# A change to a kernel

A Trainium2 kernel in raw Bass. Each change is traced through the code before it is run; then its result is given, and at the end why.

## The inputs

From the reference program:

~~~python
D_MODEL = 1024
BATCH = 1
SEQ = 1024
DEPTH = 1
CHUNK = 64
HEAD_DIM = 64
NORM_EPS = 1e-6
SB_HEADS = 4
SB_BLOCK = 128
SWA_HEADS = 4
SWA_KV_HEADS = 2
SWA_GROUP = SWA_HEADS // SWA_KV_HEADS
SWA_WINDOW = 128
SWA_WINDOW_CHUNKS = SWA_WINDOW // CHUNK
GLA_HEADS = 4
GLA_DK = 64
GLA_DV = 128
GLA_GATE_RANK = 16
GLA_GATE_TAU = 16.0
SB_W = SB_HEADS * HEAD_DIM
SWA_QW = SWA_HEADS * HEAD_DIM
SWA_KVW = SWA_KV_HEADS * HEAD_DIM
GLA_KW = GLA_HEADS * GLA_DK
GLA_VW = GLA_HEADS * GLA_DV
MIX_W = SB_W + SWA_QW + GLA_VW
IN_SPLITS = (SB_W, SB_W, SB_W, SWA_QW, SWA_KVW, SWA_KVW, GLA_KW, GLA_KW, GLA_VW, GLA_VW, GLA_GATE_RANK)
IN_W = sum(IN_SPLITS)
PEER_HEADS = 8
PEER_KEYS = 128
PEER_EXPERTS = PEER_KEYS * PEER_KEYS
PEER_DQ = 256
PEER_TOPK = 16
PEER_TOKEN_BLOCK = 128
kernel_name = "hybrid_sb_swa_gla_peer_trunk"
F32 = jnp.float32
_drawn_inputs = setup_inputs
def setup_inputs(seed: int = 0) -> dict:
    key = jax.random.key(seed)
    ks = jax.random.split(key, 20)
    n = jax.random.normal
    L, D = DEPTH, D_MODEL
    return {
        "x": n(ks[0], (BATCH, SEQ, D), F32),
        "c": n(ks[1], (BATCH, D), F32),
        "w_ada": n(ks[2], (L, D, 6 * D), F32) * (0.3 * D ** -0.5),
        "b_ada": n(ks[3], (L, 6 * D), F32) * 0.01,
        "g_norm_mix": 1.0 + 0.02 * n(ks[4], (L, D), F32),
        "w_in": n(ks[5], (L, D, IN_W), F32) * D ** -0.5,
        "g_q": 1.0 + 0.02 * n(ks[6], (L, HEAD_DIM), F32),
        "g_k": 1.0 + 0.02 * n(ks[7], (L, HEAD_DIM), F32),
        "sinks": 0.5 * n(ks[8], (L, SWA_HEADS), F32),
        "w_gla_a": n(ks[9], (L, GLA_GATE_RANK, GLA_KW), F32) * GLA_GATE_RANK ** -0.5,
        "b_gla_a": 0.01 * n(ks[10], (L, GLA_KW), F32),
        "g_mix_out": 1.0 + 0.02 * n(ks[11], (L, MIX_W), F32),
        "w_out": n(ks[12], (L, MIX_W, D), F32) * MIX_W ** -0.5,
        "g_norm_ffn": 1.0 + 0.02 * n(ks[13], (L, D), F32),
        "w_peer_q": n(ks[14], (L, D, PEER_HEADS * PEER_DQ), F32) * D ** -0.5,
        "peer_keys": n(ks[15], (L, 2, PEER_KEYS, PEER_DQ // 2), F32) * (PEER_DQ // 2) ** -0.5,
        "peer_u": n(ks[16], (L, PEER_EXPERTS, D), F32) * D ** -0.5,
        "peer_v": n(ks[17], (L, PEER_EXPERTS, D), F32),
    }
def setup_inputs(seed=0):
    import zlib
    import numpy as np
    out = dict(_drawn_inputs(seed))
    spreads = {}
    factors = {'b_ada': 3.414,
     'g_norm_mix': 6.988,
     'g_q': 8.0,
     'g_k': 8.0,
     'sinks': 8.0,
     'w_gla_a': 3.623,
     'b_gla_a': 64.0,
     'g_mix_out': 21.594,
     'g_norm_ffn': 26.198}
    for name, (base, spread) in spreads.items():
        noise = np.random.default_rng([zlib.crc32(name.encode()), seed]).standard_normal(out[name].shape)
        drawn = base * np.exp(spread * noise) if base else spread * noise
        out[name] = __import__('jax').numpy.asarray(drawn.astype(out[name].dtype))
    for name, factor in factors.items():
        out[name] = (out[name] * factor).astype(out[name].dtype)
    return out
~~~

## The kernel

This version passes the check below. Parts that the changes do not touch are left out, as marked.

~~~python
from contextlib import ExitStack
import numpy as np
import concourse.bass as bass
from concourse import mybir
F32 = mybir.dt.float32
F32R = mybir.dt.float32r
BF16 = mybir.dt.bfloat16
U32 = mybir.dt.uint32
ALU = mybir.AluOpType
ACT = mybir.ActivationFunctionType
AX = mybir.AxisListType
LINE = 512
P = 128
T = 1024
NT = T // P
D = 1024
KD = D // P
HALF = 512
EPS = 1e-6
HD = 64
H = 4
DV = 128
# ... lines 23 to 25 left out
TAU = 16.0
# ... lines 27 to 32 left out
TMW = 256
# ... lines 34 to 37 left out
NA = 4
NB_TILES = NT - NA
TA = NA * P
TBD = NB_TILES * P
# ... lines 42 to 44 left out
        self.eng, self.sem, self.n = eng, sem, 0
# ... lines 46 to 59 left out
def allocators(nc, ctx):
    def sb(name, shape, dt=F32):
        return ctx.enter_context(nc.sbuf_tensor(name, shape, dt, align_bytes=LINE if dt is F32R else 32))
    def ps(name, shape, dt=F32):
        return ctx.enter_context(nc.psum_tensor(name, shape, dt))
# ... lines 65 to 68 left out
class Norm:
    def __init__(self, nc, ctx, k, src, which, hi, lo, tag):
        sb, ps, sem = allocators(nc, ctx)
        self.nc, self.k, self.src, self.which, self.hi, self.lo = nc, k, src, which, hi, lo
# ... lines 73 to 80 left out
        self.turned = ps(tag + "turned", [P, 2, KD, P])
# ... lines 82 to 86 left out
    def columns(self, parts, n):
        per = NT // len(parts)
        return parts[n // per][:, :, n % per * P:(n % per + 1) * P]
    def load(self, sp, n):
        if n >= 4:
            sp.wait_ge(self.normed, n - 3)
        sp.dma_start(self.x[:, n % 4], self.src[n * P:(n + 1) * P, :]).then_inc(self.x_in[n % 4], 16)
    def deviation(self, act, n):
# ... lines 95 to 100 left out
        self.nc.scalar.activation(self.std[:, n:n + 1], self.ssq[:, n:n + 1], ACT.Sqrt, bias=self.eps[:, 0:1],
                                  scale=1.0 / D).then_inc(self.std_ready, 1)
    def split_high(self, act, n):
        act.wait_ge(self.full_ready, n + 1)
        self.nc.scalar.activation(self.columns(self.hi, n), self.full[:, n % 2], ACT.Copy).then_inc(self.hi_ready, 1)
# ... lines 106 to 125 left out
    def split_low(self, pool, n):
        pool.wait_ge(self.hi_ready, n + 1)
        self.nc.gpsimd.tensor_tensor(self.columns(self.lo, n), self.full[:, n % 2],
                                     self.columns(self.hi, n).bitcast(F32), ALU.subtract).then_inc(self.lo_ready, 1)
# ... lines 130 to 154 left out
def adaln_and_norm(nc, k, d, constants, hi, lo):
    with ExitStack() as ctx:
        sb, ps, sem = allocators(nc, ctx)
        norm = Norm(nc, ctx, k, d["x"], 0, (hi,), (lo,), "n1_")
        HJ = KD // 2
        BUF = 4
# ... lines 161 to 169 left out
        w_in = [sem(f"ada_w_in{b}") for b in range(BUF)]
        const_in, c_in, small_in, c_sig_ready, c_ready, row_ready, row_taken, vec = map(sem, (
# ... lines 172 to 253 left out
def project_in(nc, k, d, hi, lo, fm, tm, wide_row):
    with ExitStack() as ctx:
        sb, ps, sem = allocators(nc, ctx)
        raw = sb("w_in_raw", [P, 2, KD * TMW])
        whi = sb("w_in_hi", [P, 2, KD * TMW], F32R)
        wlo = sb("w_in_lo", [P, KD * TMW], F32R)
# ... lines 260 to 278 left out
        ada_used, row_ready, row_taken, vec, act_vec = map(sem, (
# ... lines 280 to 287 left out
        PAIRS = NTM // 2
# ... lines 289 to 325 left out
        with nc.Block(no_gpsimd_drain=True) as block:
# ... lines 327 to 352 left out
            def _(act):
# ... lines 354 to 357 left out
                def exponentials(g):
# ... lines 359 to 362 left out
                    nc.scalar.activation(decay[:, g].rearrange("p (t n) -> p t n", t=NT), ends, ACT.Exp,
                                         scale=1.0 / TAU).then_inc(e_ready, 1)
# ... lines 365 to 542 left out
def stick_breaking(nc, k, d, fm, tm, o, w_out, clear):
    HQ = NT // 2
    PAIRS = H // 2
    units = [(pair, half, j) for pair in range(PAIRS) for half in (1, 0) for j in range(HQ * half + HQ - 1, -1, -1)]
# ... lines 547 to 564 left out
    with ExitStack() as ctx:
        sb, ps, sem = allocators(nc, ctx)
# ... lines 567 to 583 left out
        with nc.Block(no_gpsimd_drain=True) as block:
# ... lines 585 to 720 left out
            def _(pool):
# ... lines 722 to 726 left out
                def scale(m, part):
# ... lines 728 to 767 left out
            def _(act):
# ... lines 769 to 778 left out
                for u in range(len(units)):
# ... lines 780 to 786 left out
                    if u == SQRT_AT:
                        act.wait_ge(eps_ready, 1)
                        act.wait_ge(summed, NT)
                        nc.scalar.activation(std[:, :, H:2 * H], ssq[:, :, H:2 * H], ACT.Sqrt, bias=eps[:, 0:1],
                                             scale=1.0 / HD)
                        nc.scalar.activation(std[:, :, 2 * H:], ssq[:, :, 2 * H:], ACT.Sqrt, bias=eps[:, 0:1],
                                             scale=1.0 / DV).then_inc(rooted, 1)
                        load_exp_and_ln(nc)
                act.wait_ge(head_summed, 2 * H - 1)
                nc.scalar.activation(std[:, :, 0:H], ssq[:, :, 0:H], ACT.Sqrt, bias=eps[:, 0:1],
                                     scale=1.0 / HD).then_inc(head_rooted, 1)
def sliding_window(nc, k, d, tm, o):
    W2 = 2 * P
    with ExitStack() as ctx:
        sb, ps, sem = allocators(nc, ctx)
# ... lines 802 to 814 left out
        raw = ps("sw_raw", [P, H, W2])
        turned = ps("sw_turned", [P, 2 * H, P])
# ... lines 817 to 941 left out
def gated_linear(nc, k, d, fm, tm, decays, o, clear):
    with ExitStack() as ctx:
        sb, ps, sem = allocators(nc, ctx)
# ... lines 945 to 961 left out
        gl_in, kend_ready, kt_ready, k_ready, upd_ready, state_ready, score_ready, att_ready, out_ready, out_taken, \
            zeroed, square_ready, ssq_ready, std_ready, rstd_ready, qk_steps = map(sem, (
# ... lines 964 to 968 left out
        with nc.Block() as block:
# ... lines 970 to 989 left out
            def _(pe):
# ... lines 991 to 1004 left out
                def scores(m):
# ... lines 1006 to 1012 left out
                    mm.then_inc(score_ready, 1)
# ... lines 1014 to 1042 left out
            def _(act):
                for g in range(2):
                    act.wait_ge(kt_ready, g + 1)
                    nc.scalar.activation(kend[:, :, g * P:(g + 1) * P], big[:, g].rearrange("p (t c) -> p t c", t=NT),
                                         ACT.Copy).then_inc(k_ready, 1)
                act.wait_ge(ssq_ready, NT)
                nc.scalar.activation(ssq[:], ssq[:], ACT.Sqrt, bias=eps[:, 0:1], scale=1.0 / HD).then_inc(std_ready, 1)
                for m in range(NT):
                    act.wait_ge(out_ready, m + 1)
                    nc.scalar.activation(o[:, m, 512:T].rearrange("p (g r c) -> p r g c", g=2, r=2), out, ACT.Copy).then_inc(out_taken, 1)
            @block.vector
            def _(dve):
# ... lines 1055 to 1079 left out
                for m in range(NT):
# ... lines 1081 to 1086 left out
                    dve.wait_ge(score_ready, m + 1)
# ... lines 1088 to 1091 left out
def split_in_place(nc, ctx, name, shape, side="left"):
    start = -(-nc.sbuf_base // LINE) * LINE
    raw = ctx.enter_context(nc.sbuf_tensor(name, shape, F32, side=side, align_bytes=LINE))
    low = nc.alloc_sbuf_tensor_at(name + "_low", shape, F32R, offset=nc.sbuf_top if side == "right" else start)
    return raw, low
# ... lines 1097 to 1100 left out
        sb, _, sem = allocators(nc, ctx)
# ... lines 1102 to 1113 left out
class OutWeights:
    def __init__(self, d, first, arrived):
        self.d, self.first, self.arrived = d, first, arrived
# ... lines 1117 to 1123 stand in the diff
        PIECES = 4
        KQ = KD // PIECES
        hi = sb("po_hi", [P, 2, KD, P], F32R)
# ... lines 1127 to 1139 stand in the diff
            = map(sem, ("po_turned_ready", "po_hi_ready", "po_lo_ready", "po_whi_ready", "po_wlo_ready", "po_y_ready",
                        "po_gated_ready", "po_x1_ready", "po_stored", "n2_ssq_ready", "n2_std_ready", "n2_rstd_ready",
                        "n2_normed", "n2_turned_ready", "n2_full_ready", "n2_hi_ready", "n2_lo_ready", "n2_eps_ready"))
        units = [(s, 2 * p + b) for p in range(NT // 2) for s in range(2) for b in range(2)]
        ends = [units.index((1, t)) for t in range(NT)]
        def rows(a, t):
            return a[t * P:(t + 1) * P, :]
        def columns(parts, t):
            return parts[t // NA][:, :, t % NA * P:(t % NA + 1) * P]
        def slot(t):
            return x[:, t % SLOTS]
        def blocks(t):
            return x[:, t % SLOTS].rearrange("p (k c) -> p k c", k=KD)
        with nc.Block(no_gpsimd_drain=True) as block:
            @block.sync
            def _(sp):
                w_out.load(sp, 1, raw[1])
                for t in range(NT):
# ... lines 1158 to 1164 stand in the diff
                    pool.wait_ge(x1_ready, ends[t] + 1)
                    pool.dma_start(rows(x1, t), o[:, t]).then_inc(stored, 16)
                def split_low(t):
                    pool.wait_ge(hi2_ready, t + 1)
# ... lines 1169 to 1178 stand in the diff
                def split_w(s, q):
# ... lines 1180 to 1186 stand in the diff
                        act.wait_ge(y_ready, ends[t - 2] + 1)
                    nc.scalar.activation(hi[:, t % 2], turned[:, t % 2], ACT.Copy).then_inc(hi_ready, 1)
                def deviation(t):
                    act.wait_ge(x1_ready, ends[t] + 1)
                    nc.scalar.activation(slot(t), o[:, t], ACT.Square, accum_out=ssq[:, t:t + 1]).then_inc(ssq_ready, 1)
                    act.wait_ge(ssq_ready, t + 1)
                    nc.scalar.activation(std[:, t:t + 1], ssq[:, t:t + 1], ACT.Sqrt, bias=eps[:, 0:1],
                                         scale=1.0 / D).then_inc(std_ready, 1)
                def modulated_high(t):
                    act.wait_ge(full_ready, t + 1)
                    nc.scalar.activation(columns(his, t), blocks(t), ACT.Copy).then_inc(hi2_ready, 1)
                split_w(0, 0)
                split_high(0)
                for q in range(1, PIECES):
                    split_w(0, q)
                split_high(1)
                for q in range(PIECES):
                    split_w(1, q)
                act.wait_ge(eps_ready, 1)
                for p in range(0, NT, 2):
# ... lines 1207 to 1212 stand in the diff
                        deviation(t)
                modulated_high(NT - 2)
                modulated_high(NT - 1)
            @block.vector
            def _(dve):
# ... lines 1218 to 1224 stand in the diff
                    if t >= 2:
                        dve.wait_ge(y_ready, ends[t - 2] + 1)
                    nc.vector.tensor_tensor(lo[:, t % 2], turned[:, t % 2], hi[:, t % 2].bitcast(F32),
                                            ALU.subtract).then_inc(lo_ready, 1)
                def residual(n):
                    s, t = units[n]
                    at = slice(s * HALF, (s + 1) * HALF)
                    dve.wait_ge(y_ready, n + 1)
                    nc.vector.tensor_tensor(o[:, t, at], y[:, n % 2], k.gate1[:, at], ALU.mult).then_inc(gated_ready, 1)
                    dve.wait_ge(gated_ready, n + 1)
                    dve.wait_ge(x_in[t % SLOTS], 16 * (t // SLOTS + 1))
                    nc.vector.tensor_tensor(o[:, t, at], o[:, t, at], x[:, t % SLOTS, at], ALU.add).then_inc(x1_ready, 1)
                def normalise(t):
                    dve.wait_ge(std_ready, t + 1)
                    nc.vector.reciprocal(rstd[:, t:t + 1], std[:, t:t + 1]).then_inc(rstd_ready, 1)
                    dve.wait_ge(rstd_ready, t + 1)
                    nc.vector.tensor_scalar(slot(t), o[:, t], rstd[:, t:t + 1], None, ALU.mult).then_inc(normed, 1)
# ... lines 1242 to 1248 stand in the diff
                split_w(0, 0)
                split_low(0)
                for q in range(1, PIECES):
                    split_w(0, q)
                split_low(1)
                for q in range(PIECES):
                    split_w(1, q)
                for p in range(0, NT, 2):
# ... lines 1257 to 1260 left out
                    for b in range(2):
                        residual(2 * p + 2 + b)
                        if p + b + 2 < NT:
                            split_low(p + b + 2)
# ... lines 1265 to 1270 stand in the diff
                    if t >= 2:
                        pe.wait_ge(lo_ready, t - 1)
                    for j in range(KD):
                        mm = nc.tensor.transpose(turned[:, t % 2, j], o[:, t, j * P:(j + 1) * P], k.ident[:])
# ... lines 1275 to 1284 stand in the diff
                for n, (s, t) in enumerate(units):
                    if s == 0:
                        pe.wait_ge(lo_ready, t + 1)
                    if n >= 2:
                        pe.wait_ge(gated_ready, n - 1)
# ... lines 1290 to 1296 stand in the diff
                    mm.then_inc(y_ready, 1)
                    if s == 0:
                        if t + 2 < NT:
                            turn(t + 2)
# ... lines 1301 to 1307 stand in the diff
    def __init__(self, nc, ctx, d, hi, lo, acts, tag, inputs):
        sb, ps, sem = allocators(nc, ctx)
        self.nc, self.src, self.hi, self.lo, self.acts = nc, d["peer_u"], hi, lo, acts
        self.u, self.uhi, self.ulo = inputs.u, inputs.uhi, inputs.ulo
        self.out = sb(tag + "act", [P, 2, TA])
        self.ps = ps(tag + "dots", [P, 2, TA])
# ... lines 1314 to 1317 left out
    def load(self, sp, n, c):
        src = self.src[n] if isinstance(n, int) else self.src[bass.ds(n, 1)].rearrange("a p k i -> (a p) k i")
        sp.dma_start(self.u[:, c], src).then_inc(self.u_in[c], 16)
    def load_first(self, sp):
        self.load(sp, 0, 0)
        self.load(sp, 1, 1)
    def load_and_store(self, sp, n, c, more):
        if more:
            sp.wait_ge(self.ulo_ready, n + 1)
            self.load(sp, n + 2, c)
# ... lines 1328 to 1333 left out
    def split_high(self, act, n, c, turn, first):
        act.wait_ge(self.u_in[c], 16 * turn + 16)
        if not first:
            act.wait_ge(self.dots_ready, n - 1)
        self.nc.scalar.activation(self.uhi[:, c], self.u[:, c], ACT.Copy).then_inc(self.uhi_ready, 1)
    def split_low(self, dve, n, c, first):
        dve.wait_ge(self.uhi_ready, n + 1)
        if not first:
            dve.wait_ge(self.dots_ready, n - 1)
        for kk in (slice(0, KD // 2), slice(KD // 2, KD)):
            last = self.nc.vector.scalar_tensor_tensor(self.ulo[:, c, kk], self.uhi[:, c, kk].bitcast(F32), -1.0,
                                                       self.u[:, c, kk], ALU.mult, ALU.add)
        last.then_inc(self.ulo_ready, 1)
# ... lines 1347 to 1350 left out
        for kk in range(KD):
# ... lines 1352 to 1355 left out
        for kk in range(KD):
# ... lines 1357 to 1359 left out
    def gelu(self, act, n, c, turn, first):
# ... lines 1361 to 1363 left out
        self.nc.scalar.activation(self.out[:, c], self.ps[:, c], ACT.Gelu).then_inc(self.gelu_ready, 1)
class ExpertInputs:
    def __init__(self, nc, ctx, d):
        sem = allocators(nc, ctx)[2]
        def sb(name, shape, dt=F32):
            return ctx.enter_context(nc.sbuf_tensor(name, shape, dt, side="right", align_bytes=LINE if dt is F32R else 32))
# ... lines 1370 to 1385 left out
    def high_u(self, act, c, turn):
        act.wait_ge(self.u_in[c], 16 * turn + 16)
        self.nc.scalar.activation(self.uhi[:, c], self.u[:, c], ACT.Copy).then_inc(self.uhi_ready, 1)
    def low_u(self, dve, n, c):
        dve.wait_ge(self.uhi_ready, n + 1)
        for kk in (slice(0, KD // 2), slice(KD // 2, KD)):
# ... lines 1392 to 1397 left out
class RouteInputs:
    def __init__(self, nc, ctx, d):
# ... lines 1400 to 1410 stand in the diff
    WIDE = ROWS * TOPK
    CAND = WIDE + (TOPK - ROWS) * SHORT
    assert all((a + 1) * (b + 1) > TOPK for a in range(ROWS, TOPK) for b in range(SHORT, TOPK))
    LOWEST = -3.0e38
# ... lines 1415 to 1420 stand in the diff
        dense_gate = sb("ro_dense_gate", [P, NB_TILES, P])
# ... lines 1422 to 1429 stand in the diff
        top = sb("ro_top", [P, 2, NT, TOPK])
        top_at = sb("ro_top_at", [P, 2, NT, TOPK], U32)
# ... lines 1432 to 1440 left out
        pick = sb("ro_pick", [P, NT, TOPK, TOPK], BF16)
        equal = sb("ro_equal", [P, PH * TOPK * TOPK])
# ... lines 1443 to 1452 stand in the diff
        gate_placed = [sem(f"ro_gate_placed{t}") for t in range(NB_TILES)]
        stream.stores = [(a, 16 * KEYS // 2) for a in ahead.stored]
        TAIL = range(PH * PER_HEAD, KEYS)
        with nc.Block(no_gpsimd_drain=True) as block:
            @block.sync
            def _(sp):
# ... lines 1459 to 1462 left out
                sp.wait_ge(lo_ready, 2)
                sp.dma_start(raw[:], d["w_peer_q"][1]).then_inc(w_in, 16)
                chunks(0)
                with sp.Fori(1, PH - 1) as h:
                    sp.wait_ge(lo_ready, 2 * h + 2)
                    sp.dma_start(raw[:], d["w_peer_q"][bass.ds(h + 1, 1)].rearrange("a p b k c -> (a p) b k c")).then_inc(w_in, 16)
# ... lines 1469 to 1479 left out
            def _(pool):
                elements = scratch[:].rearrange("a i t -> (a i t)").unsqueeze(1)
                places = dense_place[:].rearrange("p q t -> p (q t)")
                def split(h, p):
                    pool.wait_ge(hi_ready, 2 * h + p + 1)
                    nc.gpsimd.tensor_tensor(wlo[:, p], raw[:, p], whi[:, p].bitcast(F32),
                                            ALU.subtract).then_inc(lo_ready, 1)
                def place_gates(h):
# ... lines 1488 to 1491 left out
                    for q in range(TOPK * h, TOPK * h + TOPK):
                        for t in range(NB_TILES):
                            i = q * NB_TILES + t
                            nc.gpsimd.indirect_dma_start(
# ... lines 1496 to 1503 stand in the diff
                            split(h + 1, p)
                    if h:
# ... lines 1506 to 1508 left out
                    pool.wait_ge(gate_placed[t], 16 * P)
            @block.tensor
# ... lines 1511 to 1528 stand in the diff
                    pe.wait_ge(qT_ready, 2 * h + p + 1)
                    if not first or p:
                        pe.wait_ge(score_ready, 2 * h + p)
                    for t in range(NT):
                        mm = nc.tensor.matmul(s_ps[:, t], qT[:, p, t * P:(t + 1) * P], keys[:, p],
                                              start=True, stop=True)
                    mm.then_inc(s_ready, 1)
# ... lines 1536 to 1538 left out
                def head(h, first):
                    queries(h, 0, first)
                    if not first:
                        dots(h, 0, first)
                    queries(h, 1, first)
# ... lines 1544 to 1555 left out
            def _(act):
                def split(h, p):
                    act.wait_ge(w_in, 16 * h + 16)
                    nc.scalar.activation(whi[:, p], raw[:, p], ACT.Copy).then_inc(hi_ready, 1)
                def head(h, first, last):
                    def queries(p):
# ... lines 1562 to 1568 stand in the diff
                            act.wait_ge(score_used, h)
                        nc.scalar.activation(score[:, p], s_ps[:], ACT.Copy).then_inc(score_ready, 1)
                    def chunks(pair):
                        for c in range(2):
                            n, turn = PER_HEAD * h + 2 * pair + c, PER_HEAD // 2 * h + pair
                            ahead.gelu(act, n, c, turn, first and pair == 0)
                            ahead.split_high(act, n + 2, c, turn + 1, False)
                    for p in range(2):
                        queries(p)
                        if not last:
                            split(h + 1, p)
# ... lines 1580 to 1585 left out
                    scores(1)
                    for pair in range(0 if first else 2, PER_HEAD // 2):
                        chunks(pair)
# ... lines 1589 to 1596 stand in the diff
                with act.Fori(1, PH - 1) as h:
                    head(h, False, False)
                head(PH - 1, False, True)
                for n in TAIL:
                    ahead.gelu(act, n, n % 2, n // 2, False)
                    if n + 2 < KEYS:
                        ahead.split_high(act, n + 2, n % 2, n // 2 + 1, False)
# ... lines 1604 to 1608 left out
            def _(dve):
                def gates(h, link, low_half):
                    dve.wait_ge(exp_ready, h + 1)
# ... lines 1612 to 1614 left out
                    nc.vector.scalar_tensor_tensor(dense_expert[:, :, at], second_key[:, NA:, at], float(KEYS),
                                                   first_key[:, NA:, at], ALU.mult, ALU.add)
# ... lines 1617 to 1621 left out
                    if h == 0:
                        nc.vector.tensor_copy(dense_gate[:, :, at], gate[:, NA:, at]).then_inc(dense_ready, 1)
# ... lines 1624 to 1634 left out
                    nc.vector.tensor_tensor(dense_gate[:, :, at], gate[:, NA:, at], before[:], ALU.add).then_inc(dense_ready, 1)
                def head(h, first, final=False):
# ... lines 1637 to 1661 left out
                    dve.wait_ge(score_ready, 2 * h + 2)
# ... lines 1663 to 1665 left out
                    nc.vector.tensor_copy(top_key[:], top_at[:]).then_inc(score_used, 1)
# ... lines 1667 to 1679 left out
                    nc.vector.tensor_tensor(shifted[:], best[:], best[:, :, 0:1].to_broadcast([P, NT, TOPK]),
                                            ALU.subtract).then_inc(shifted_ready, 1)
# ... lines 1682 to 1697 left out
                def link(ins):
                    links[0] += 1
                    ins.then_inc(vec, 1)
                    dve.wait_ge(vec, links[0])
                    dve.nop(nofuse=True)
                dve.wait_ge(const_in, 32)
# ... lines 1704 to 1727 left out
def experts(nc, k, d, hi, lo, total, scratch, acts, sparse, x1, result, stream):
# ... lines 1729 to 1735 left out
    with ExitStack() as ctx:
        sb, ps, sem = allocators(nc, ctx)
# ... lines 1738 to 1741 left out
        whi = sb("ex_whi", [P, 2, 2, TBD], F32R)
        wlo = sb("ex_wlo", [P, 2, 2, TBD], F32R)
# ... lines 1744 to 1755 left out
        vhi_ready, vlo_ready, dots_ready, gelu_ready, weighted, whi_ready, wlo_ready, \
            y_ready, y_added, held_ready, pick_weighted, row_added, prod_ready = map(sem, (
# ... lines 1758 to 1772 left out
        with nc.Block(no_gpsimd_drain=True) as block:
# ... lines 1774 to 1871 left out
            def _(act):
# ... lines 1873 to 1875 left out
                def multiply(s, b, j, first):
# ... lines 1877 to 1881 left out
                    nc.scalar.activation(prod[:, h], ring[:, i, h * HALF:(h + 1) * HALF], ACT.Copy,
                                         scale=present[:, b, i:i + 1]).then_inc(prod_ready, 1)
                stream.high_u(act, 1, 0)
                stream.stores_done(act)
                def stage(s, b, first, last):
# ... lines 1887 to 1891 left out
                    for c in range(2):
# ... lines 1893 to 1906 left out
                        nc.scalar.activation(whi[:, b, c], dots[:, c], ACT.Copy).then_inc(whi_ready, 1)
# ... lines 1908 to 1912 left out
            def _(dve):
# ... lines 1914 to 1918 left out
                def add(s, n, first):
                    dst = total[:, NA + (HELD + n) // 2, n % 2 * HALF:(n % 2 + 1) * HALF]
                    dve.wait_ge(y_ready, ADDED * s + n + 1)
# ... lines 1922 to 1934 left out
                def low_weights(s, b, c):
                    dve.wait_ge(whi_ready, 2 * s + c + 1)
                    low_part(wlo[:, b, c], whi[:, b, c], dots[:, c]).then_inc(wlo_ready, 1)
# ... lines 1938 to 1941 left out
                def add_row(s, j, first):
# ... lines 1943 to 1947 left out
                    else:
                        dve.wait_ge(row_added, 2 * PER * s + j - 2 * NA + 1)
                        nc.vector.tensor_tensor(total[:, t, at], total[:, t, at], prod[:, h], ALU.add).then_inc(row_added, 1)
                stream.low_u(dve, 1, 1)
                def stage(s, b, first, last):
# ... lines 1953 to 1962 left out
                    for c in range(2):
                        n = 2 * s + c
                        if not first:
                            dve.wait_ge(y_ready, ADDED * s - ADDED)
# ... lines 1967 to 2014 left out
class Sparse:
    def __init__(self, nc, ctx):
        def sb(name, shape, dt=F32):
            return ctx.enter_context(nc.sbuf_tensor(name, shape, dt, side="right"))
# ... lines 2019 to 2022 left out
def trunk(nc, d, out):
    TAKEN.clear()
    x1 = nc.dram_tensor("x1_scratch", [T, D], F32)
    gates = nc.dram_tensor("gate_scratch", [KEYS, P, TBD], F32)
    acts = nc.dram_tensor("act_scratch", [KEYS, P, TA], F32)
    with ExitStack() as ctx:
        sb, ps, sem = allocators(nc, ctx)
        k = Kept()
        k.ident = sb("ident", [P, P])
        k.shift, k.scale = sb("shift", [P, 2, KD]), sb("scale", [P, 2, KD])
        k.gate2 = sb("gate2", [P, D])
        with ExitStack() as mix:
            def sbm(name, shape, dt=F32):
                return mix.enter_context(nc.sbuf_tensor(name, shape, dt, side="right"))
# ... lines 2037 to 2039 left out
            names = ("ident", "neg_tri", "neg_ones", "sb_far", "sb_near")
            with ExitStack() as parts:
                sbp = allocators(nc, parts)[0]
                k.neg_tri, k.neg_ones, k.sb_far, k.sb_near = (sbp(n, [P, P]) for n in names[1:])
                constants = tuple(zip((k.ident, k.neg_tri, k.neg_ones, k.sb_far, k.sb_near), names))
                with ExitStack() as normed:
                    hi, lo = (normed.enter_context(nc.sbuf_tensor(n, [P, KD, T], F32R, side="right", align_bytes=LINE))
                              for n in ("h_hi", "h_lo"))
                    adaln_and_norm(nc, k, d, constants, hi, lo)
                    fm = sbp("fm", [P, NFM, T])
                    tm = sbp("tm", [P, NT, NTM * TMW])
                    wide_row = sbp("wide_row", [P, T])
                    project_in(nc, k, d, hi, lo, fm, tm, wide_row)
# ... lines 2053 to 2056 left out
                w_out = OutWeights(d, split_in_place(nc, mix, "w_out_first", [P, KD, HALF], "right"), [sem(f"w_out_arrived{s}") for s in range(2)])
                sliding_window(nc, k, d, tm, o)
                stick_breaking(nc, k, d, fm, tm, o, w_out, clear)
            hi_b, lo_b = sb("h2_hi_b", [P, KD, TBD], F32R), sb("h2_lo_b", [P, KD, TBD], F32R)
            picks = ctx.enter_context(ExitStack())
            sbp = allocators(nc, picks)[0]
# ... lines 2063 to 2069 stand in the diff
        route(nc, k, d, (hi_a, hi_b), (lo_a, lo_b), sparse, acts, gates, first, stream)
        routing.close()
        picks.close()
        total = sb("total", [P, NT, D])
        experts(nc, k, d, hi_b, lo_b, total, gates, acts, sparse, x1, out, stream)
def _layout(inputs):
    def rep(a, shape):
        return np.ascontiguousarray(np.broadcast_to(a, shape))
    def col(a):
        return np.ascontiguousarray(np.asarray(a).reshape(-1, P).T)
    x = {n: np.asarray(a) for n, a in inputs.items()}
    order = np.array(SWA_ORDER)
    w_in = x["w_in"][0]
    cuts = np.cumsum([0, 256, 256, 256, 256, 128, 128, 256, 256, 512, 512, RANK])
    sb_q, sb_k, sb_v, sw_q, sw_k, sw_v, gl_q, gl_k, gl_v, gl_g, gl_r = (
        w_in[:, a:b] for a, b in zip(cuts[:-1], cuts[1:]))
    sw_q = sw_q.reshape(D, H, HD)[:, order].reshape(D, H * HD)
    def blocks(w, wide):
        return np.ascontiguousarray(w.reshape(KD, P, -1, wide).transpose(2, 1, 0, 3).reshape(-1, P, KD * wide))
# ... lines 2089 to 2096 left out
    return {
        "x": x["x"][0], "w_ada": x["w_ada"][0], "w_out": x["w_out"][0],
# ... lines 2099 to 2102 left out
        "w_in_fm": blocks(np.concatenate([sb_q, sb_k, gl_q, gl_k], 1), P),
        "w_in_lr": blocks(gl_r, RANK)[0],
# ... lines 2105 to 2133 left out
~~~

## The check

Each version is built for the chip and then run in the instruction-level simulator with its race detector on. The run must end, and the outputs must be finite and agree with the reference within bounds. A version can fail by a data race, a semaphore race, a deadlock, NaN or inf, wrong values, a read of memory that it has not written, or a refusal by the build. The simulator fills memory that was never written with NaN and refuses most reads of bytes that still belong to an earlier tile. The race detector takes semaphore waits and drains, with what follows from them, as order. Queue order serves between TensorE's matmuls and transposes, except in the row-tile case below; on another engine it does not order a compute instruction's write after an earlier compute instruction's read, whatever the distance. It also counts as data races, when nothing orders them, two engines on one PSUM bank and 32-partition quadrant, reads included; two matmuls from different row tiles of one tiling mode into one bank and quadrant; and two Pool instructions in which different Q7 cores both read or both write the same 16 partitions, the cores being counted from each operand's start partition. A wait on an engine's compute instruction covers its earlier compute instructions. Most reads of SBUF or PSUM bytes last written under another tensor's name are refused, padding included.

## Change 1, to the kernel above

~~~diff
--- before.py
+++ after.py
@@ -1117,7 +1117,7 @@
     def load(self, sp, half, dst):
         sp.dma_start(dst[:], self.d["w_out"][:, half * HALF:(half + 1) * HALF]
                      .rearrange("(k p) n -> p k n", p=P)).then_inc(self.arrived[half], 16)
-def project_out_and_norm(nc, k, d, o, w_out, x1, his, los, load_ahead):
+def project_out_and_norm(nc, k, d, o, w_out, x1, his, los, queries):
     with ExitStack() as ctx:
         sb, ps, sem = allocators(nc, ctx)
         SLOTS = 3
@@ -1127,13 +1127,15 @@
         lo = sb("po_lo", [P, 2, KD, P], F32R)
         second, second_low = split_in_place(nc, ctx, "po_w_second", [P, KD, HALF])
         raw, wlo = (w_out.first[0], second), (w_out.first[1], second_low)
-        whi = sb("po_whi", [P, 2, KD, HALF], F32R)
+        whi = (queries.as_out_weights(), sb("po_whi", [P, KD, HALF], F32R))
         x = sb("po_x", [P, SLOTS, D])
         ssq, std, rstd = (sb("po_" + n, [P, NT]) for n in ("ssq", "std", "rstd"))
         eps = sb("po_eps", [P, 1])
-        turned = ps("po_turned", [P, 2, KD, P])
+        q_ps = queries.q_ps
+        turned = q_ps[:].rearrange("p b (k c) -> p b k c", c=P)
         y = ps("po_y", [P, 2, HALF])
         turned2 = ps("po_turned2", [P, KD, P])
+        normed_banks = [turned2[:]] * (NT - 1) + [y[:].rearrange("p s (k c) -> p (s k) c", c=P)]
         x_in = [sem(f"po_x_in{b}") for b in range(SLOTS)]
         turned_ready, hi_ready, lo_ready, whi_ready, wlo_ready, y_ready, gated_ready, x1_ready, stored, \
             ssq_ready, std_ready, rstd_ready, normed, turned2_ready, full_ready, hi2_ready, lo2_ready, eps_ready \
@@ -1158,7 +1160,7 @@
                     if t >= SLOTS:
                         sp.wait_ge(lo2_ready, t - SLOTS + 1)
                     sp.dma_start(slot(t), rows(d["x"], t)).then_inc(x_in[t % SLOTS], 16)
-                load_ahead(sp)
+                queries.load(sp)
             @block.gpsimd
             def _(pool):
                 def store(t):
@@ -1169,10 +1171,15 @@
                     nc.gpsimd.tensor_tensor(columns(los, t), blocks(t), columns(his, t).bitcast(F32),
                                             ALU.subtract).then_inc(lo2_ready, 1)
                 for p in range(0, NT, 2):
+                    if p == NT - 2:
+                        for i in range(2):
+                            queries.split_low(pool, i)
                     store(p)
                     store(p + 1)
                     split_low(p)
-                    split_low(p + 1)
+                    if p < NT - 2:
+                        split_low(p + 1)
+                pool.wait_ge(lo2_ready, NT - 1)
                 pool.wait_ge(stored, 16 * NT)
             @block.scalar
             def _(act):
@@ -1180,7 +1187,7 @@
                     if q == 0:
                         act.wait_ge(w_out.arrived[s], 16)
                     at = slice(q * KQ, (q + 1) * KQ)
-                    nc.scalar.activation(whi[:, s, at], raw[s][:, at], ACT.Copy).then_inc(whi_ready, 1)
+                    nc.scalar.activation(whi[s][:, at], raw[s][:, at], ACT.Copy).then_inc(whi_ready, 1)
                 def split_high(t):
                     act.wait_ge(turned_ready, t + 1)
                     if t >= 2:
@@ -1207,6 +1214,11 @@
                     if p:
                         modulated_high(p - 2)
                         modulated_high(p - 1)
+                    if p == NT - 2:
+                        act.wait_ge(y_ready, units.index((0, NT - 1)) + 1)
+                        act.wait_ge(queries.w_in, 16)
+                        for i in range(2):
+                            queries.split_high(act, i)
                     for t in (p, p + 1):
                         if t + 2 < NT:
                             split_high(t + 2)
@@ -1218,7 +1230,7 @@
                 def split_w(s, q):
                     dve.wait_ge(whi_ready, PIECES * s + q + 1)
                     at = slice(q * KQ, (q + 1) * KQ)
-                    nc.vector.tensor_tensor(wlo[s][:, at], raw[s][:, at], whi[:, s, at].bitcast(F32),
+                    nc.vector.tensor_tensor(wlo[s][:, at], raw[s][:, at], whi[s][:, at].bitcast(F32),
                                             ALU.subtract).then_inc(wlo_ready, 1)
                 def split_low(t):
                     dve.wait_ge(hi_ready, t + 1)
@@ -1242,7 +1254,7 @@
                 def modulate(t):
                     dve.wait_ge(turned2_ready, t + 1)
                     for j in range(KD):
-                        last = nc.vector.tensor_scalar(blocks(t)[:, j], turned2[:, j], k.scale[:, 1, j:j + 1],
+                        last = nc.vector.tensor_scalar(blocks(t)[:, j], normed_banks[t][:, j], k.scale[:, 1, j:j + 1],
                                                        k.shift[:, 1, j:j + 1], ALU.mult, ALU.add)
                     last.then_inc(full_ready, 1)
                 nc.vector.memset(eps[:], EPS).then_inc(eps_ready, 1)
@@ -1265,6 +1277,9 @@
                         normalise(p + b)
                 modulate(NT - 2)
                 modulate(NT - 1)
+                dve.wait_ge(hi2_ready, NT)
+                nc.vector.tensor_tensor(columns(los, NT - 1), blocks(NT - 1), columns(his, NT - 1).bitcast(F32),
+                                        ALU.subtract)
             @block.tensor
             def _(pe):
                 def turn(t):
@@ -1275,10 +1290,12 @@
                     mm.then_inc(turned_ready, 1)
                 def turn_normed(t):
                     pe.wait_ge(normed, t + 1)
-                    if t:
+                    if t == NT - 1:
+                        pe.wait_ge(gated_ready, 2 * NT)
+                    elif t:
                         pe.wait_ge(full_ready, t)
                     for j in range(KD):
-                        mm = nc.tensor.transpose(turned2[:, j], slot(t)[:, j * P:(j + 1) * P], k.ident[:])
+                        mm = nc.tensor.transpose(normed_banks[t][:, j], slot(t)[:, j * P:(j + 1) * P], k.ident[:])
                     mm.then_inc(turned2_ready, 1)
                 turn(0)
                 turn(1)
@@ -1290,7 +1307,7 @@
                     for kk in range(KD):
                         if t == 0 and kk % KQ == 0:
                             pe.wait_ge(wlo_ready, PIECES * s + kk // KQ + 1)
-                        for a, b in ((hi, whi[:, s]), (hi, wlo[s]), (lo, whi[:, s])):
+                        for a, b in ((hi, whi[s]), (hi, wlo[s]), (lo, whi[s])):
                             mm = nc.tensor.matmul(y[:, n % 2], a[:, t % 2, kk], b[:, kk],
                                                   start=kk == 0 and a is hi and b is not wlo[s],
                                                   stop=kk == KD - 1 and a is lo)
@@ -1301,7 +1318,13 @@
                         if t >= 2:
                             turn_normed(t - 2)
                 turn_normed(NT - 2)
+                pe.wait_ge(lo_ready, NT)
+                pe.wait_ge(lo2_ready, NA)
+                queries.high_products(pe, q_ps, 0, 0, (his[0], los[0]))
                 turn_normed(NT - 1)
+                queries.high_products(pe, q_ps, 1, 0, (his[0], los[0]))
+                for i in range(2):
+                    queries.low_products(pe, q_ps, i, 0, his[0])
 PER_HEAD = 12
 LEAD = 4
 class Ahead:
@@ -1400,11 +1423,35 @@
         sb, ps, sem = allocators(nc, ctx)
         self.d = d
         self.raw, self.keys, self.iota = sb("ro_raw", [P, 2, KD, P]), sb("ro_keys", [P, 2, KEYS]), sb("ro_iota", [P, TOPK])
-        self.w_in, self.const_in = nc.alloc_semaphore("ro_w_in"), nc.alloc_semaphore("ro_const_in")
+        self.split = sb("ro_w_split", [P, 2, 2, KD, P], F32R)
+        self.whi, self.wlo = self.split[:, 0], self.split[:, 1]
+        self.w_in, self.const_in, self.hi_ready, self.lo_ready = (
+            nc.alloc_semaphore(n) for n in ("ro_w_in", "ro_const_in", "ro_hi_ready", "ro_lo_ready"))
+        self.nc, self.q_ps = nc, ps("ro_q_ps", [P, 2, T])
     def load(self, sp):
         sp.dma_start(self.raw[:], self.d["w_peer_q"][0]).then_inc(self.w_in, 16)
         sp.dma_start(self.keys[:], self.d["peer_keys_T"]).then_inc(self.const_in, 16)
         sp.dma_start(self.iota[:], self.d["iota_rep"][:, 0:TOPK]).then_inc(self.const_in, 16)
+    def as_out_weights(self):
+        return self.split[:].rearrange("p a b k c -> p (a b k c)").rearrange("p (k n) -> p k n", k=KD)
+    def split_high(self, act, p):
+        self.nc.scalar.activation(self.whi[:, p], self.raw[:, p], ACT.Copy).then_inc(self.hi_ready, 1)
+    def split_low(self, pool, p):
+        pool.wait_ge(self.hi_ready, p + 1)
+        self.nc.gpsimd.tensor_tensor(self.wlo[:, p], self.raw[:, p], self.whi[:, p].bitcast(F32),
+                                     ALU.subtract).then_inc(self.lo_ready, 1)
+    def high_products(self, pe, q_ps, p, s, b):
+        pe.wait_ge(self.hi_ready, p + 1)
+        for kk in range(KD):
+            for a in b:
+                self.nc.tensor.matmul(q_ps[:, p, s * HALF:(s + 1) * HALF], self.whi[:, p, kk], a[:, kk],
+                                      start=kk == 0 and a is b[0], stop=False)
+    def low_products(self, pe, q_ps, p, s, b):
+        pe.wait_ge(self.lo_ready, p + 1)
+        for kk in range(KD):
+            mm = self.nc.tensor.matmul(q_ps[:, p, s * HALF:(s + 1) * HALF], self.wlo[:, p, kk], b[:, kk],
+                                       start=False, stop=kk == KD - 1)
+        return mm
 def route(nc, k, d, hi, lo, sparse, acts, scratch, inputs, stream):
     ROWS = 3
     SHORT = 4
@@ -1415,6 +1462,7 @@
     with ExitStack() as ctx:
         sb, ps, sem = allocators(nc, ctx)
         first_key, second_key, gate = (sb(n, [P, NT, P]) for n in ("first_key", "second_key", "pick_gate"))
+        q_ps = inputs.q_ps
         ahead = Ahead(nc, ctx, d, hi[0], lo[0], acts, "ra_", stream)
         expert = sb("ro_expert", [P, NA, P])
         dense_expert = sb("ro_dense_expert", [P, NB_TILES, P])
@@ -1422,8 +1470,7 @@
         before = sb("ro_before", [P, NB_TILES, TOPK])
         dense_place = sb("ro_dense_place", [P, P, NB_TILES], U32)
         raw, keys, iota, w_in, const_in = inputs.raw, inputs.keys, inputs.iota, inputs.w_in, inputs.const_in
-        whi = sb("ro_whi", [P, 2, KD, P], F32R)
-        wlo = sb("ro_wlo", [P, 2, KD, P], F32R)
+        whi, wlo, hi_ready, lo_ready = inputs.whi, inputs.wlo, inputs.hi_ready, inputs.lo_ready
         qT = sb("ro_qT", [P, 2, T])
         score = sb("ro_score", [P, 2, NT, KEYS])
         rest = sb("ro_rest", [P, NT, KEYS])
@@ -1443,10 +1490,9 @@
         shifted = sb("ro_shifted", [P, NT, TOPK])
         total = sb("ro_total", [P, NT])
         inverse = sb("ro_inverse", [P, NT])
-        q_ps = ps("ro_q_ps", [P, T])
         s_ps = ps("ro_s_ps", [P, NT, KEYS])
-        hi_ready, lo_ready, q_ready, qT_ready, s_ready, score_ready, score_used, shifted_ready, \
-            exp_ready, vec = map(sem, ("ro_hi_ready", "ro_lo_ready", "ro_q_ready", "ro_qT_ready",
+        q_ready, qT_ready, s_ready, score_ready, score_used, shifted_ready, \
+            exp_ready, vec = map(sem, ("ro_q_ready", "ro_qT_ready",
                                        "ro_s_ready", "ro_score_ready", "ro_score_used", "ro_shifted_ready",
                                        "ro_exp_ready", "ro_vec"))
         token_ready, expert_ready, dense_ready = map(sem, ("ro_token_ready", "ro_expert_ready", "ro_dense_ready"))
@@ -1496,8 +1542,6 @@
                                 elements, bass.IndirectOffsetOnAxis(ap=places[:, i:i + 1], axis=0),
                                 dense_gate[:, t, q:q + 1], None).then_inc(gate_placed[t], 16)
                 nc.gpsimd.iota(sparse.token[:], [[P, NA]], 0, 1, True).then_inc(token_ready, 1)
-                for p in range(2):
-                    split(0, p)
                 for h in range(PH):
                     if h + 1 < PH:
                         for p in range(2):
@@ -1511,18 +1555,21 @@
             def _(pe):
                 pe.wait_ge(const_in, 32)
                 def queries(h, p, first):
+                    if first:
+                        inputs.high_products(pe, q_ps, p, 1, (hi[1], lo[1]))
+                        inputs.low_products(pe, q_ps, p, 1, hi[1]).then_inc(q_ready, 1)
+                        return
                     pe.wait_ge(hi_ready, 2 * h + p + 1)
-                    if not first or p:
-                        pe.wait_ge(qT_ready, 2 * h + p)
+                    pe.wait_ge(qT_ready, 2 * h + p - 1)
                     for s in range(2):
                         for kk in range(KD):
                             for b in (hi, lo):
-                                nc.tensor.matmul(q_ps[:, s * HALF:(s + 1) * HALF], whi[:, p, kk], b[s][:, kk],
+                                nc.tensor.matmul(q_ps[:, p, s * HALF:(s + 1) * HALF], whi[:, p, kk], b[s][:, kk],
                                                  start=kk == 0 and b is hi, stop=False)
                     pe.wait_ge(lo_ready, 2 * h + p + 1)
                     for s in range(2):
                         for kk in range(KD):
-                            mm = nc.tensor.matmul(q_ps[:, s * HALF:(s + 1) * HALF], wlo[:, p, kk], hi[s][:, kk],
+                            mm = nc.tensor.matmul(q_ps[:, p, s * HALF:(s + 1) * HALF], wlo[:, p, kk], hi[s][:, kk],
                                                   start=False, stop=kk == KD - 1)
                     mm.then_inc(q_ready, 1)
                 def scores(h, p, first):
@@ -1562,7 +1609,7 @@
                         act.wait_ge(q_ready, 2 * h + p + 1)
                         if not first:
                             act.wait_ge(s_ready, 2 * h + p - 1)
-                        nc.scalar.activation(qT[:, p], q_ps[:], ACT.Copy).then_inc(qT_ready, 1)
+                        nc.scalar.activation(qT[:, p], q_ps[:, p], ACT.Copy).then_inc(qT_ready, 1)
                     def scores(p):
                         act.wait_ge(s_ready, 2 * h + p + 1)
                         if not first:
@@ -1589,8 +1636,6 @@
                 def exponents(h):
                     act.wait_ge(shifted_ready, h + 1)
                     nc.scalar.activation(shifted[:], shifted[:], ACT.Exp).then_inc(exp_ready, 1)
-                for p in range(2):
-                    split(0, p)
                 for c in range(2):
                     ahead.split_high(act, c, c, 0, True)
                 head(0, True, False)
@@ -2063,7 +2108,7 @@
             hi_a, lo_a = sbp("h2_hi_a", [P, KD, TA], F32R), sbp("h2_lo_a", [P, KD, TA], F32R)
             routing = picks.enter_context(ExitStack())
             first = RouteInputs(nc, routing, d)
-            project_out_and_norm(nc, k, d, o, w_out, x1, (hi_a, hi_b), (lo_a, lo_b), first.load)
+            project_out_and_norm(nc, k, d, o, w_out, x1, (hi_a, hi_b), (lo_a, lo_b), first)
         recycle(nc)
         sparse = Sparse(nc, ctx)
         stream = ExpertInputs(nc, ctx, d)
~~~

### Trace

1. Hunks in order.
- `project_out_and_norm` takes `queries` in place of `load_ahead`.
- `whi[0]` becomes a view of `ro_w_split`; `turned` becomes a view of `ro_q_ps` [P, 2, T]; `normed_banks[7]` is `y`.
- SP: `queries.load(sp)`.
- Pool: `queries.split_low` 0 and 1 at p = 6; `split_low(7)` is dropped; a wait `lo2_ready >= 7` is added.
- ACT: `whi[s]` indexing; at p = 6 waits on `y_ready` and `w_in`, then `queries.split_high` twice.
- DVE: `whi[s]`; `modulate` reads `normed_banks[t]`; a new final subtract writes `columns(los, 7)`.
- PE: `turn_normed(7)` waits `gated_ready >= 16` and writes `y`; early query matmuls go into `q_ps[:, p, 0:512]`.
- `RouteInputs` gains `split`, `hi_ready`, `lo_ready`, `q_ps` and five methods.
- `route` takes these from `inputs`, drops both `split(0, p)` loops, indexes `q_ps[:, p]`, and waits `qT_ready >= 2h+p-1`.

2. PSUM space. `ro_q_ps` is 8 KiB per partition, 4 banks. In `project_out_and_norm`: 4 + `y` 2 + `turned2` 2 = 8 banks. In `route`: 4 + `dots` [P, 2, 512] 2 + `s_ps` [P, 8, KEYS] 2 = 8, with KEYS = 128. The Trainium skill, "PSUM — Partial Sum Buffer", gives 8 banks per partition, so both phases fit exactly. `routing.close()` frees the tensor before `experts`. SBUF: `ro_w_split` is 2·2·8·128·4 = 16 KiB, which replaces half of the old 32 KiB `po_whi` and the two 8 KiB `route` tiles, so nothing grows.

3. Units. `units` runs (0,0),(0,1),(1,0),(1,1),(0,2),… up to n = 12 (0,6), 13 (0,7), 14 (1,6), 15 (1,7). `ends[t]` = 2, 3, 6, 7, 10, 11, 14, 15.

4. Does `queries.split_high` overwrite `whi[0]` while PE reads it? `whi[0]` covers all 4096 elements of `split`. Its last PE reader is unit 13, and `act.wait_ge(y_ready, units.index((0, NT - 1)) + 1)` asks for 14. DVE's reads in `split_w(0, q)` end before `wlo_ready` 4, which PE waited for in unit 0. ACT is therefore covered. Pool's `split_low(pool, i)` writes `split[:, 1]`, the upper half of `whi[0]`, after `hi_ready >= i+1`, and so inherits the `y_ready` 14 order. Both views carry the name `ro_w_split`. `ro_raw` is ordered for ACT by `w_in >= 16`, one DMA on that semaphore, and for Pool through `hi_ready`.

5. Deadlock around `w_in`? SP issues `queries.load` after the load of x tile 7, which waits `lo2_ready >= 7-3+1 = 5`. That needs Pool `split_low(4)` in trip p = 4, which needs `hi2_ready >= 5`, from `modulated_high(4)`. ACT issues `modulated_high(4)` and `(5)` at p = 6 before the new waits. They need `full_ready` 5 and 6, from `modulate(4)` and `(5)`, which need `turn_normed(4)` and `(5)`. The branch line above `if t >= 2: turn_normed(t - 2)` is the else of `if s == 0`, so these come after units 14 and 15. Those units need `gated_ready >= 13` and `>= 14`, from `residual(12)` and `residual(13)`.

6. Does `residual(13)` block DVE? It has t = 7. After its multiply, which gives `gated_ready` 14, it waits `x_in[7 % 3 = 1] >= 16·(2+1) = 48`, the load of tile 7. That load needs `lo2_ready` 5, hence `modulate(4)`. `residual(12)` needs tile 6, `lo2_ready` 4, hence `modulate(3)`. Lines 1257 to 1260, which place these DVE calls, are left out. This chain is untouched by the diff, and the new ACT waits stand after `modulated_high(5)`. With PE placing `turn_normed(4)` after unit 14, DVE would block on tile 7 before `residual(14)` unless `modulate(4)` precedes that wait; unit 14 needs only `gated_ready` 13, so `turn_normed(4)` can run. Step 5 assumed the else branch, but the indentation puts `if t >= 2` one level inside a branch whose head is not printed, so its exact place is unknown. In either place the new waits (`y_ready` 14, `w_in` 16) rest only on work that ACT issued earlier: `split_high(7)` at p = 4 and `modulated_high(4)`. Pool's wait `hi_ready` at p = 6 comes after `split_low(4)`, which SP's wait needs at most. No cycle forms.

7. Early query matmuls against `turned`. `q_ps[:, p, 0:512]` is `turned[:, p, 0:4]`, banks 0 and 2. The last readers are ACT `split_high(6)`, `(7)` and DVE `split_low(6)`, `(7)`. `pe.wait_ge(lo_ready, NT)` covers DVE, and DVE waited `hi_ready >= t+1`, covering ACT. The operands `his[0]` and `los[0]` hold tiles 0 to 3; `pe.wait_ge(lo2_ready, NA)` covers `los`, and Pool waited `hi2_ready` for each. The groups for p = 0 and 1 lie in different banks. `turn_normed(7)` between them writes `y`, so no written-bits are cleared. Each group starts once, at `kk == 0 and a is b[0]`, and stops in `low_products`.

8. `turn_normed(7)` into `y`. `y` has two banks, read last by `residual(14)` and `residual(15)`; `gated_ready >= 16` closes both. The view is [P, 8, 128], matching `turned2`. `modulate(6)` reads `turned2` meanwhile, in other banks. `modulate(7)` waits `turned2_ready >= 8`. It writes `slot(7)`, which those transposes read, under the same wait. Dropping `full_ready` 7 is harmless, since `turned2` is not written.

9. The final DVE subtract. It waits `hi2_ready >= 8`, so `columns(his, 7)` is written. `blocks(7)` was written by DVE's own `modulate(7)`, whose `full_ready` 8 ACT awaited before incrementing, so the same-engine read is ordered. DVE already writes float32r tiles with `tensor_tensor` into `lo`; all operands are SBUF at partition 0. It carries no increment; its reader is PE in `route`, across the block end and `recycle(nc)`. Only the GpSimd drain is switched off by `no_gpsimd_drain=True`. The bodies of the block end and `recycle` are not printed.

10. Pool's tail. `lo2_ready` now reaches 7, and `pool.wait_ge(lo2_ready, NT - 1)` covers `split_low(6)` and the earlier `queries.split_low` writes. `queries.split_low(pool, 1)` and its neighbours touch disjoint bytes from start partition 0, so no two Q7 cores share partitions.

11. `route` semaphores. `hi_ready` and `lo_ready` enter at 2. They come from `nc.alloc_semaphore`, like `w_in`, whose value 16 `route` already relies on across `recycle`. `sp.wait_ge(lo_ready, 2)` passes; the reload of `raw` follows Pool's reads. Pool `split(1, 0)` waits 3, given by ACT `split(1, 0)`. ACT writes `whi[:, p]` after `queries(p)` waited `q_ready >= p+1`, which `low_products(...).then_inc(q_ready, 1)` gives after the last read of `whi` and `wlo`.

12. `route` banks. For h = 0 PE writes banks 1 and 3; ACT reads `q_ps[:, p]` after `q_ready`. For h = 1, p = 0 the wait is `qT_ready >= 1`, the copy of (0, 0); for p = 1 it is 2. For h = 7, p = 1 it is 14, the copy of (6, 1), increment 2·6+1+1 = 14. ACT reading `q_ps[:, 0]` while PE writes `q_ps[:, 1]` uses different banks.

13. Weighing. No printed line shows a fault. The riskiest new access is the overwrite of `whi[0]` through `ro_w_split`, closed by `act.wait_ge(y_ready, 14)`, followed by the matmuls into `turned`'s banks, closed by `pe.wait_ge(lo_ready, NT)`. The residual risk lies in the unprinted block end and `recycle`. The version should pass.

Verdict before the run: it passes the check (chance of passing: 80 in 100).

### Result

The version passed the check. It also gave the right result on a Trainium2 chip.

## Why change 1 passed

A near version read memory that it had not written, or went out of bounds:

~~~text
RuntimeError: Attempt to read data for psum tensor ro_q_ps (id: 15) accessed memory that's potentially conflicting with
  - po_turned (line 64, 
~~~

From that version to this one:

~~~diff
--- before.py
+++ after.py
@@ -1132,8 +1132,8 @@
         ssq, std, rstd = (sb("po_" + n, [P, NT]) for n in ("ssq", "std", "rstd"))
         eps = sb("po_eps", [P, 1])
-        turned = ps("po_turned", [P, 2, KD, P])
+        q_ps = queries.q_ps
+        turned = q_ps[:].rearrange("p b (k c) -> p b k c", c=P)
         y = ps("po_y", [P, 2, HALF])
         turned2 = ps("po_turned2", [P, KD, P])
-        q_ps = turned[:].rearrange("p b k c -> p b (k c)")
         normed_banks = [turned2[:]] * (NT - 1) + [y[:].rearrange("p s (k c) -> p (s k) c", c=P)]
         x_in = [sem(f"po_x_in{b}") for b in range(SLOTS)]
@@ -1428,5 +1428,5 @@
         self.w_in, self.const_in, self.hi_ready, self.lo_ready = (
             nc.alloc_semaphore(n) for n in ("ro_w_in", "ro_const_in", "ro_hi_ready", "ro_lo_ready"))
-        self.nc = nc
+        self.nc, self.q_ps = nc, ps("ro_q_ps", [P, 2, T])
     def load(self, sp):
         sp.dma_start(self.raw[:], self.d["w_peer_q"][0]).then_inc(self.w_in, 16)
@@ -1463,5 +1463,5 @@
         sb, ps, sem = allocators(nc, ctx)
         first_key, second_key, gate = (sb(n, [P, NT, P]) for n in ("first_key", "second_key", "pick_gate"))
-        q_ps = ps("ro_q_ps", [P, 2, T])
+        q_ps = inputs.q_ps
         ahead = Ahead(nc, ctx, d, hi[0], lo[0], acts, "ra_", stream)
         expert = sb("ro_expert", [P, NA, P])
~~~

The weakest point is the query product for tokens 0 to 511. It is accumulated in `project_out_and_norm` and first read in `route`, where `nc.scalar.activation(qT[:, p], q_ps[:, p], ACT.Copy)` takes all 1024 columns. In `route` the `if first:` branch writes only `s` = 1, columns 512 to 1023. Columns 0 to 511 (the first and third of the tensor's four banks) come from `queries.high_products(pe, q_ps, 0, 0, ...)`, its twin for p = 1, and `low_products`.

The deciding rule is the check's: most reads of bytes last written under another tensor's name are refused. The near version wrote those columns through a view of `po_turned` and allocated `ro_q_ps` afresh in `route`. Its message names that pair: a read of `ro_q_ps` conflicting with `po_turned`. The reading instruction is not named; it is likely that copy.

Here `self.nc, self.q_ps = nc, ps("ro_q_ps", [P, 2, T])` allocates one tensor in `RouteInputs`. `turned` is a view of it, and `route` takes `q_ps = inputs.q_ps`, so writer and reader share name and address. `pe.wait_ge(lo_ready, NT)` keeps the early matmuls behind the last reads of `turned`. On a chip the near version would depend on both allocations landing on the same banks (not run).

The trace in hindsight. The forecast was right. Steps 4, 7 and 8 closed the new overwrites with the right waits. The trace never stated that columns 0 to 511 of `ro_q_ps` cross into `route` under one name; step 12 says only that PE writes banks 1 and 3.

Step 6 is false in "its exact place is unknown": `if t >= 2:` stands at the depth of `if t + 2 < NT:`, under `if s == 0:`, so `turn_normed(4)` and `(5)` follow units 12 and 13. Step 5's "else of `if s == 0`" and "after units 14 and 15" are false likewise, as is step 6's placing of `turn_normed(4)` after unit 14; units 12 and 13 need `gated_ready` 11 and 12, not 13 and 14.

Steps 6, 9 and 11 rested on left-out lines. The pass settles the doubts on the block end, `recycle` and the final subtract without an increment.

To carry over. When matmuls are moved into an earlier phase and their PSUM result is read in a later one, check that one allocation spans both phases and that every column read was last written under that tensor's name.
